# A change to a kernel

A Trainium2 kernel in Tile. Each change is traced through the code before it is run; then its result is given, and at the end why.

## The inputs

From the reference program:

~~~python
D_MODEL = 1024
BATCH = 1
SEQ = 1024
DEPTH = 2
N_MIXERS = 2
N_DIFF = (DEPTH + 1) // 2
N_GLA = DEPTH // 2
DIFF_HEADS = 8
DIFF_HEAD_DIM = 64
DIFF_V_DIM = 2 * DIFF_HEAD_DIM
DIFF_WIDTH = DIFF_HEADS * 2 * DIFF_HEAD_DIM
ROPE_THETA = 10000.0
Q_BLOCK = 128
LAMBDA_INIT_STD = 0.1
GLA_HEADS = 4
GLA_KEY_DIM = D_MODEL // 2
GLA_VAL_DIM = D_MODEL
GLA_DK = GLA_KEY_DIM // GLA_HEADS
GLA_DV = GLA_VAL_DIM // GLA_HEADS
GLA_GATE_RANK = 16
GLA_GATE_TEMP = 16.0
GLA_CHUNK = 64
D_FF = 2816
CONV_WIDTH = 3
NORM_EPS = 1e-6
kernel_name = 'hybrid_diffattn_gla_convffn'
_drawn_inputs = setup_inputs
def setup_inputs(seed: int = 0) -> dict:
    key = jax.random.key(seed)
    ks = jax.random.split(key, 20)
    f32 = jnp.float32
    def w(k, shape, fan_in):
        return jax.random.normal(k, shape, f32) * (fan_in ** -0.5)
    def gain(k, shape):
        return 1.0 + 0.01 * jax.random.normal(k, shape, f32)
    return {
        'x': jax.random.normal(ks[0], (BATCH, SEQ, D_MODEL), f32),
        'norm_mix': gain(ks[1], (DEPTH, D_MODEL)),
        'norm_ffn': gain(ks[2], (DEPTH, D_MODEL)),
        'norm_final': gain(ks[3], (D_MODEL,)),
        'diff_w_qkv': w(ks[4], (N_DIFF, D_MODEL, 3 * DIFF_WIDTH), D_MODEL),
        'diff_w_o': w(ks[5], (N_DIFF, DIFF_WIDTH, D_MODEL), DIFF_WIDTH),
        'diff_lambda': LAMBDA_INIT_STD * jax.random.normal(ks[6], (N_DIFF, 4, DIFF_HEAD_DIM), f32),
        'diff_subln': gain(ks[7], (N_DIFF, DIFF_V_DIM)),
        'gla_w_in': w(ks[8], (N_GLA, D_MODEL, 2 * GLA_KEY_DIM + 2 * GLA_VAL_DIM), D_MODEL),
        'gla_w_a1': w(ks[9], (N_GLA, D_MODEL, GLA_GATE_RANK), D_MODEL),
        'gla_w_a2': w(ks[10], (N_GLA, GLA_GATE_RANK, GLA_KEY_DIM), GLA_GATE_RANK),
        'gla_b_a': 0.1 * jax.random.normal(ks[11], (N_GLA, GLA_KEY_DIM), f32),
        'gla_norm': gain(ks[12], (N_GLA, GLA_DV)),
        'gla_w_o': w(ks[13], (N_GLA, GLA_VAL_DIM, D_MODEL), GLA_VAL_DIM),
        'ffn_w_up': w(ks[14], (DEPTH, D_MODEL, 2 * D_FF), D_MODEL),
        'ffn_conv_w': w(ks[15], (DEPTH, CONV_WIDTH, 2 * D_FF), CONV_WIDTH),
        'ffn_conv_b': 0.01 * jax.random.normal(ks[16], (DEPTH, 2 * D_FF), f32),
        'ffn_w_down': w(ks[17], (DEPTH, D_FF, D_MODEL), D_FF),
    }
def setup_inputs(seed=0):
    import zlib
    import numpy as np
    out = dict(_drawn_inputs(seed))
    spreads = {}
    factors = {'norm_mix': 3.114,
     'norm_ffn': 5.679,
     'norm_final': 35.906,
     'diff_subln': 5.497,
     'gla_norm': 64.0,
     'ffn_conv_b': 5.743,
     'gla_b_a': 2.875}
    for name, (base, spread) in spreads.items():
        noise = np.random.default_rng([zlib.crc32(name.encode()), seed]).standard_normal(out[name].shape)
        drawn = base * np.exp(spread * noise) if base else spread * noise
        out[name] = __import__('jax').numpy.asarray(drawn.astype(out[name].dtype))
    for name, factor in factors.items():
        out[name] = (out[name] * factor).astype(out[name].dtype)
    return out
~~~

## The kernel

This version passes the check below. Parts that the changes do not touch are left out, as marked.

~~~python
import math
from contextlib import ExitStack, contextmanager, nullcontext
import numpy as np
import concourse.bass as bass
import concourse.tile as tile
from concourse import mybir
from concourse._compat import with_exitstack
F32 = mybir.dt.float32
F32R = mybir.dt.float32r
I32 = mybir.dt.int32
AF = mybir.ActivationFunctionType
ALU = mybir.AluOpType
PSUM = bass.MemoryType.PSUM
DRAM = bass.MemoryType.DRAM
P = 128
D = 1024
T = 1024
NT = T // P
KT = D // P
EPS = 1e-6
HEADS = 8
ROPE_THETA = 10000.0
LAMBDA_INIT = 0.8 - 0.6 * math.exp(-0.3 * 0)
NEG = -1.0e30
GH = 4
DK = 128
DV = 256
CH = 128
NCH = T // CH
LEVELS = (64, 32, 16, 8, 4, 2, 1)
FF = 2816
NF = FF // P
UNITS = (0, 1, 1, 0, 1, 1, 1, 1)
UNITS_LAST = (1, 1, 1, 1, 1, 1, 1, 2)
UNITS_FIRST = (0, 0, 1, 1, 1, 1, 1, 1)
@with_exitstack
def trunk(ctx, tc, x, norm_mix, norm_ffn, norm_final, wqk, wv, w_o, lam_in, subln,
# ... lines 38 to 40 left out
    const = ctx.enter_context(tc.tile_pool(name="const", bufs=1))
    wpool = ctx.enter_context(tc.tile_pool(name="wpool", bufs=2))
    small = ctx.enter_context(tc.tile_pool(name="small", bufs=4))
    slots = ctx.enter_context(tc.tile_pool(name="slots", bufs=1))
    psb = ctx.enter_context(tc.tile_pool(name="psb", bufs=2, space=PSUM))
    psm = ctx.enter_context(tc.tile_pool(name="psm", bufs=4, space=PSUM))
    dram = ctx.enter_context(tc.tile_pool(name="dram", bufs=1, space=DRAM))
    ident = const.tile([P, P], F32, name="ident")
    ones_f = const.tile([P, P], F32, name="ones_f")
    nc.vector.memset(ones_f, 1.0)
    ones = const.tile([P, P], F32R, name="ones")
    nc.vector.tensor_copy(ones, ones_f)
    mhalf = const.tile([P, 1], F32, name="mhalf")
    nc.vector.memset(mhalf, -0.5)
    XH = const.tile([P, KT, T], F32R, name="XH")
    XL = const.tile([P, KT, T], F32R, name="XL")
    o_scr = dram.tile([2 * HEADS, P, T], F32, name="o_scr")
    h_scr = dram.tile([NT, P, D], F32, name="h_scr")
    r_scr = dram.tile([2, NT, P, D], F32, name="r_scr")
    g_scr = dram.tile([2, NF, P, T], F32, name="g_scr")
    def f32(ap):
        return ap.bitcast(F32)
    def slot(i, name, dt=F32, shape=None):
        return slots.tile(shape or [P, 1024], dt, name=name, tag=f"s{i}")
    class Ring:
        def __init__(self, ids, dt=F32):
            self.ids, self.n, self.dt = ids, 0, dt
        def __call__(self, name, shape=None, dt=None):
            i = self.ids[self.n % len(self.ids)]
            self.n += 1
            return slot(i, name, dt or self.dt, shape)
    def mm_ps(name):
        return psm.tile([P, 512], F32, name=name, tag="mm")
    def big_ps(name):
        return psb.tile([P, 1024], F32, name=name, tag="big")
    last_load = []
    def staged(src):
        st = wpool.tile([P, 1024], F32, name="st", tag="st", bufs=3)
        last_load.append(nc.sync.dma_start(st, src))
        return st
    order, loaded = [], []
    def prefetch(eng_lo=None):
        while len(loaded) < 2 and order and order[0] is not None:
            s = order.pop(0)
            loaded.append((s, split_w(s, eng_lo)))
    def load_w(src, eng_lo=None):
        prefetch(eng_lo)
        s, w = loaded.pop(0)
        assert str(s) == str(src), (s, src)
        return w
    def split_w(src, eng_lo=None):
        st = staged(src)
        hi, lo = (wpool.tile([P, 1024], F32R, name="w" + z, tag="w" + z, bufs=2) for z in "hl")
        nc.scalar.copy(hi, st)
        (eng_lo or nc.gpsimd).tensor_tensor(lo, st, f32(hi), op=ALU.subtract)
        return hi, lo
    def split(st, ih, il, name, eng_lo=None):
        h, lo = slot(ih, name + "h", F32R), slot(il, name + "l", F32R)
        nc.scalar.copy(h, st)
        (eng_lo or nc.gpsimd).tensor_tensor(lo, st, f32(h), op=ALU.subtract)
        return h, lo
    queue = []
    @contextmanager
    def in_order(new=False):
        with tc.issue_after(queue[-1]) if queue and not new else nullcontext():
            yield
        queue[:] = [next(i for i in reversed(nc.cur_bb.bb.instructions) if i.engine == mybir.EngineType.PE)]
    def mm3(ps, ah, al, bh, bl, first, last, **kw):
        nc.tensor.matmul(ps, lhsT=ah, rhs=bh, start=first, stop=False, **kw)
        nc.tensor.matmul(ps, lhsT=ah, rhs=bl, start=False, stop=False, **kw)
        nc.tensor.matmul(ps, lhsT=al, rhs=bh, start=False, stop=last, **kw)
    def project_T(ps, w, hf):
        wh, wl = (z.rearrange("p (k c) -> p k c", k=KT) for z in w)
        for k in range(KT):
            mm3(ps, wh[:, k, :], wl[:, k, :], XH[:, k, half(hf)], XL[:, k, half(hf)],
                k == 0, k == KT - 1)
    def project_tok(ps, w2, t):
        for k in range(KT):
            wh, wl = (z.rearrange("p (k c) -> p k c", k=4) for z in w2[k // 4])
            tok = slice(t * P, (t + 1) * P)
            mm3(ps, XH[:, k, tok], XL[:, k, tok], wh[:, k % 4, :], wl[:, k % 4, :],
                k == 0, k == KT - 1)
    def half(hf):
        return slice(512 * hf, 512 * hf + 512)
    def load_gain(src):
        return staged(src.broadcast_to([P, D]))
    def norm_rs(src, squares):
        ss = small.tile([P, 1], F32, name="ss")
        nc.scalar.activation(squares, src, AF.Square, accum_out=ss)
        ms = small.tile([P, 1], F32, name="ms")
        nc.vector.tensor_scalar(ms, ss, 1.0 / D, EPS, op0=ALU.mult, op1=ALU.add)
        rs = small.tile([P, 1], F32, name="rs")
        nc.gpsimd.tensor_tensor(rs, ms, mhalf, op=ALU.pow)
        return rs
    def norm_scale(src, hn, gain):
        rs = norm_rs(src, hn)
        nc.vector.scalar_tensor_tensor(hn, src, rs, gain, op0=ALU.mult, op1=ALU.mult)
        return hn
    def norm_halves(src, hn, gain):
        ss = small.tile([P, 2], F32, name="ss2")
# ... lines 141 to 143 left out
        ms = small.tile([P, 1], F32, name="ms")
        nc.vector.scalar_tensor_tensor(ms, ss[:, 0:1], EPS, ss[:, 1:2], op0=ALU.add, op1=ALU.add)
        rs = small.tile([P, 1], F32, name="rs")
# ... lines 147 to 151 left out
    def norm_to_X(hn, t):
        for g in range(2):
            pt = mm_ps("pt")
            for j in range(4):
                k = 4 * g + j
                nc.tensor.transpose(pt[:, j * P:(j + 1) * P], hn[:, k * P:(k + 1) * P], ident)
            pv = pt.rearrange("p (a b) -> p a b", a=4)
            dst = (slice(None), slice(4 * g, 4 * g + 4), slice(t * P, (t + 1) * P))
            nc.scalar.copy(XH[dst], pv)
            nc.vector.tensor_tensor(XL[dst], pv, f32(XH[dst]), op=ALU.subtract)
    class Blocks:
        def __init__(self, layer):
            self.tmp = TMP[layer]
            self.s = {n: [[slot(S_SLOTS[layer][n][2 * z + i], f"{n}{z}{i}", F32R, [P, 2, 512]) for i in range(2)]
                          for z in range(2)] for n in ("S2", "S3", "S4")}
        def parts(self, n):
            if n in self.s:
                return [[(2 * i, z) for i, z in enumerate(p)] for p in self.s[n]]
            d, tok = {"A11": (0, 0), "A12": (4, 0), "A22": (4, 1), "S1": (0, 1)}[n]
            return [[(0, X[:, d:d + 4, half(tok)])] for X in (XH, XL)]
        def operand(self, n, z, k):
            views = self.parts(n)[z]
            first, v = views[k // 2 if len(views) == 2 else 0]
            return v[:, k - first, :]
        def put(self, n, src, t):
            pt = mm_ps("pt")
            for k in range(4):
                nc.tensor.transpose(pt[:, k * P:(k + 1) * P], src[:, k * P:(k + 1) * P], ident)
            pv = pt.rearrange("p (a b) -> p a b", a=4)
            tok = slice(t * P, (t + 1) * P)
            for (k, hi), (_, lo) in zip(*self.parts(n)):
                ks = pv[:, k:k + hi.shape[1], :]
                nc.scalar.copy(hi[:, :, tok], ks)
                nc.vector.tensor_tensor(lo[:, :, tok], ks, f32(hi[:, :, tok]), op=ALU.subtract)
        def first_row(self, h0, t):
            for i, n in enumerate(("A11", "A12")):
                self.put(n, h0[:, half(i)], t)
        def sums(self, h0, h1, t):
            a11, a12, a21, a22 = h0[:, half(0)], h0[:, half(1)], h1[:, half(0)], h1[:, half(1)]
            s3 = slot(self.tmp, "tmp")[:, half(t % 2)]
            eng = nc.vector if t == 3 else nc.gpsimd
            nc.gpsimd.tensor_tensor(s3, a11, a21, op=ALU.subtract)
            eng.tensor_tensor(a21, a21, a22, op=ALU.add)
            eng.tensor_tensor(a11, a21, a11, op=ALU.subtract)
            nc.gpsimd.tensor_tensor(a12, a12, a11, op=ALU.subtract)
            return (("A22", a22), ("S2", a11), ("S3", s3), ("S1", a21), ("S4", a12))
        def others(self, blocks, t):
            for n, src in blocks:
                self.put(n, src, t)
    waiting = []
    def flush(lag=0):
        while len(waiting) > lag:
            norm_to_X(*waiting.pop(0))
    def split_rows(src, i):
        hl = slot(i, "hl", F32R, [P, 2, 512])
        nc.vector.tensor_copy(hl[:, 0, :], src)
        nc.vector.tensor_tensor(hl[:, 1, :], src, f32(hl[:, 0, :]), op=ALU.subtract)
        return hl
    def rstd_rows(hl, y, tmp, n):
        ss = mm_ps("ssp")
        nc.tensor.matmul(ss, lhsT=ones, rhs=hl[:, 0, :], start=True, stop=False)
        nc.tensor.matmul(ss, lhsT=ones, rhs=hl[:, 1, :], start=False, stop=True)
        nc.vector.tensor_scalar(tmp, ss, 1.0 / n, EPS, op0=ALU.mult, op1=ALU.add)
        nc.scalar.activation(y, tmp, AF.Ln)
        nc.scalar.activation(y, y, AF.Exp, scale=-0.5)
        nc.vector.scalar_tensor_tensor(tmp, tmp, -0.5, y, op0=ALU.mult, op1=ALU.mult)
        nc.vector.tensor_tensor(tmp, tmp, y, op=ALU.mult)
        nc.vector.scalar_tensor_tensor(y, tmp, 1.5, y, op0=ALU.add, op1=ALU.mult)
    def accumulate_tiles(res, ts, pairs):
        ps = [mm_ps("pacc") for _ in range(2 * len(ts))]
        for n, ((gh, gl), (wh, wl)) in enumerate(pairs):
            for i, p in enumerate(ps):
                tok, dh = slice(ts[i // 2] * P, (ts[i // 2] + 1) * P), i % 2
                mm3(p, gh[:, tok], gl[:, tok], wh[:, half(dh)], wl[:, half(dh)],
                    n == 0, n == len(pairs) - 1)
        for i, p in enumerate(ps):
            r, dh = res[ts[i // 2]], i % 2
            nc.vector.tensor_tensor(r[:, half(dh)], p, r[:, half(dh)], op=ALU.add)
    def accumulate_tile(res, t, pairs):
        for dh in range(2):
            ps = mm_ps("pacc")
            for n, ((gh, gl), (wh, wl)) in enumerate(pairs):
                tok = slice(t * P, (t + 1) * P)
                mm3(ps, gh[:, tok], gl[:, tok], wh[:, half(dh)], wl[:, half(dh)],
                    n == 0, n == len(pairs) - 1)
            nc.vector.tensor_tensor(res[t][:, half(dh)], ps, res[t][:, half(dh)], op=ALU.add)
    RES = ((0, 1, 2, 3, 20, 21, 4, 5), (0, 1, 18, 3, 4, 5, 19, 20))
    G_SLOTS = ({0: (8, 9), 1: (10, 12), 2: (11, 22), 3: (23, 24), 4: (25, 14), 5: (10, 12), 6: (13, 26), 7: (6, 7)},
               {0: (8, 9), 1: (26, 10), 2: (2, 21), 3: (27, 12), 4: (11, 13), 5: (26, 10), 6: (24, 25), 7: (22, 23)})
    W_SLOTS = ({4: (15, 16), 5: (8, 9)}, {2: (14, 15), 3: (16, 17), 5: (8, 9)})
    HN = ((2, 4, 3), (18, 19, 3))
    TMP = (5, 20)
    HN2 = ((3, 4, 5), (3, 19, 20))
    S_SLOTS = ({"S2": (14, 15, 16, 17), "S3": (18, 19, 22, 25), "S4": (11, 24, 23, 27)},
               {"S2": (14, 15, 16, 17), "S3": (6, 7, 2, 21), "S4": (12, 13, 27, 11)})
    UP_W = ((0, 20, 10, 12, 13, 26, 6), (0, 4, 26, 10, 24, 25, 22))
    UP_T = (7, 23)
    UP_C = ((8, 9, 7), (8, 9, 23))
    UP_U = ((4, 3, 5), (19, 3, 20))
    UP_R = ((1, 21), (1, 5))
    UP_R2 = ((2,), (18,))
    RES2 = ((14, 15, 16, 17, 18, 19, 22, 11), (14, 15, 16, 17, 6, 7, 2, 12))
    DOWN = (((0, 20, 10, 12), (13, 26, 6, 25), (24, 23, 27, 2), (1, 21, 8, 9)),
            ((0, 4, 26, 10), (24, 25, 22, 21), (13, 27, 11, 18), (1, 5, 8, 9)))
    class OutProjection:
        def __init__(self, layer, w_out, base, res_src):
            self.layer = layer
            self.slots, self.w_slots = G_SLOTS[layer], W_SLOTS[layer]
            self.w_out, self.base, self.res_src = w_out, base, res_src
            self.res, self.g, self.pairs = [None] * NT, {}, {}
            self.raw, self.late = {}, []
        def put(self, k, cols, y):
            if k not in self.g:
                ih, il = self.slots[k]
                self.g[k] = slot(ih, "gh", F32R), slot(il, "gl", F32R)
            gh, gl = self.g[k]
            nc.scalar.copy(gh[:, cols], y)
            nc.vector.tensor_tensor(gl[:, cols], y, f32(gh[:, cols]), op=ALU.subtract)
        def stage(self, k):
            if k not in self.g and k not in self.raw:
                self.raw[k] = [staged(o_scr[self.base + k])] + ([staged(self.w_out[k])] if k in self.w_slots else [])
        def prepare(self, ks):
            for k in ks:
                self.stage(k)
                g = self.g.get(k)
                if g is None:
                    g = split(self.raw[k].pop(0), *self.slots[k], "g", None if k == 2 else nc.vector)
                if k in self.w_slots:
                    w = split(self.raw[k].pop(0) if k in self.raw else staged(self.w_out[k]), *self.w_slots[k], "w")
                else:
                    w = load_w(self.w_out[k])
                self.pairs[k] = g, w
# ... lines 284 to 286 left out
            def load(t):
                self.res[t] = slot(RES[self.layer][t], f"res{t}")
                nc.sync.dma_start(self.res[t], self.res_src(t))
            def begin():
                with tc.issue_after(last_load[-1].ins):
                    for t in early:
                        load(t)
                self.prepare((0, 1))
            def unit(t):
                if t in late:
                    load(t)
                accumulate_tile(self.res, t, [self.pairs[0], self.pairs[1]])
                if t == early[-1]:
                    self.stage(2)
                if t == late[0]:
                    self.prepare((2,))
# ... lines 303 to 321 left out
            def tile(t):
                with in_order():
                    accumulate_tile(res, t, pairs)
                nc.sync.dma_start(r_scr[layer, t], res[t])
                return norm_rs(res[t], big_ps("squares"))
            def scale(t, rs):
                h = hn("hn")
                nc.vector.scalar_tensor_tensor(h, res[t], rs, gain, op0=ALU.mult, op1=ALU.mult)
                if t % 4 < 2:
                    res[t + 2] = slot(RES[layer][t], f"res{t + 2}")
                    nc.sync.dma_start(res[t + 2], r_scr[layer, t + 2])
                return h
# ... lines 334 to 350 left out
            def last():
                with in_order():
                    X.others(blocks, 3)
            return X, last
    class UpWeights:
        def __init__(self, layer):
            self.layer, self.raw, self.n, self.w = layer, {}, 0, {}
        def start(self):
            self.fetch(0)
            r1 = self.raw[0][0]
            self.block(0, "B11", r1[:, half(0)])
            self.block(0, "B21", r1[:, half(1)])
        def fetch(self, f):
            raw = self.raw[f] = [wpool.tile([P, 1024], F32, name="st", tag="st", bufs=3) for _ in range(3 if f else 2)]
            nc.sync.dma_start(raw[0], wup[self.layer, f])
            nc.sync.dma_start(raw[1], wup[self.layer, NF + f])
        def block(self, f, n, src):
            i, places = self.n % 11, UP_W[self.layer]
            self.n += 1
            tag = "w" + "hl"[(i - 7) % 2]
            w = (slot(places[i], f"uw{i}", F32R) if i < 7 else
                 wpool.tile([P, 1024], F32R, name=tag, tag=tag, bufs=2))
            nc.scalar.copy(w[:, half(0)], src)
            nc.gpsimd.tensor_tensor(w[:, half(1)], src, f32(w[:, half(0)]), op=ALU.subtract)
            self.w[f, n] = w
# ... lines 376 to 389 left out
        def others(self, f):
            _, r2, t = self.raw.pop(f)
            self.block(f, "T1", t[:, half(0)])
            self.block(f, "B22", r2[:, half(0)])
            self.block(f, "T4", t[:, half(1)])
    def ffn(layer, X, last_blocks, up, gain_src, after):
        cv = const.tile([P, 2 * NF, 4], F32, name="cv", tag="cv")
# ... lines 397 to 399 left out
        def product(ps, f, a, b, first):
            w = up.w.pop((f, b))
            with in_order():
                for k in range(4):
                    hi, lo = (slice(z * 512 + k * P, z * 512 + (k + 1) * P) for z in range(2))
                    mm3(ps, w[:, hi], w[:, lo], X.operand(a, 0, k), X.operand(a, 1, k),
                        first and k == 0, k == 3, skip_group_check=not first)
        U = {}
        def begin(f):
            x, y, rv = mm_ps("ps_x"), mm_ps("ps_y"), r_ring("rv")
            cg, cu = c_ring("cg"), c_ring("cu")
            product(x, f, "A11", "B11", True)
            nc.scalar.copy(rv[:, one], x)
            if f:
                third(f - 1)
            product(y, f, "A12", "B21", True)
            nc.vector.tensor_tensor(cg[:, one], y, rv[:, one], op=ALU.add)
            U[f] = x, rv, cg, cu
        def middle(f):
            x, rv, cg, cu = U[f]
            z = big_ps("ps_z")[:, one]
            U[f] += z,
            r2 = r2_ring("r2")[:, one]
            product(x, f, "S2", "T2", False)
            nc.scalar.copy(rv[:, two], x)
            product(z, f, "S3", "T3", True)
            product(x, f, "S1", "T1", False)
            nc.scalar.copy(r2, x)
            nc.vector.tensor_tensor(cu[:, two], z, r2, op=ALU.add)
        def third(f):
            x, _, _, cu, _ = U[f]
            product(x, f, "S4", "B22", False)
            nc.scalar.copy(cu[:, one], x)
# ... lines 433 to 470 left out
        def places(f):
            n = f % 6
            if n < 4:
                return [slot(i, z, F32R) for i, z in zip(DOWN[layer][n], ("gh", "gl", "wdh", "wdl"))]
            return [z[:, 2 * (n - 4) + i, :] for i in range(2) for z in (XH, XL)]
        def down(f):
            gh, gl, wh, wl = places(f)
            for hi, lo, src in ((wh, wl, wdn[layer, f]), (gh, gl, g_scr[layer, f])):
                st = staged(src)
                nc.scalar.copy(hi, st)
                nc.gpsimd.tensor_tensor(lo, st, f32(hi), op=ALU.subtract)
            pairs[f] = (gh, gl), (wh, wl)
        groups = [(0, 1), (2, 3, 4)] + [(f, f + 1) for f in range(5, NF - 3, 2)]
        assert groups[-1][-1] == NF - 4
# ... lines 485 to 504 left out
    def rope_stack_units(h, st, parts=False):
        roped, vt = [temps("qr"), temps("kr")], temps("vt")
        sh = slot(12, "sh")
        QL = slot(9 + 2 * (h % 2), "ql", F32R)
        QH = [slot(4 * (h % 2) + m, f"qh{m}", F32R) for m in range(2)]
        KS = [slot(4 * (h % 2) + 2 + m, f"ks{m}", F32R) for m in range(2)]
        vh, vl = (slot(18 + i, "v" + "hl"[i], F32R) for i in range(2))
        st[h] = QH, QL, KS, vh, vl
        W = {}
        lo, up = slice(0, 64), slice(64, 128)
        def rope(s, hf):
            ps = mm_ps("psq")
            project_T(ps, W[s], hf)
            cols = half(hf)
            nc.vector.stream_shuffle(sh[:, cols], ps, [(i + 16) % 32 for i in range(32)])
            r = roped[s][:, cols]
            nc.vector.tensor_tensor(r, ps, st["cos"][:, cols], op=ALU.mult)
            nc.gpsimd.tensor_tensor(sh[:, cols], sh[:, cols], st["sin"][:, cols], op=ALU.mult)
            nc.gpsimd.tensor_tensor(r, r, sh[:, cols], op=ALU.add)
        def dma(dst, src):
            nc.sync.dma_start(f32(dst), f32(src))
        def stack_q():
            nc.scalar.copy(QH[0], roped[0])
            nc.gpsimd.tensor_tensor(QL, roped[0], f32(QH[0]), op=ALU.subtract)
            dma(QH[1][up], QH[0][up])
            dma(QH[1][lo], QH[0][up])
            dma(QH[0][up], QH[0][lo])
        def stack_k():
            kl = slot(12, "kl", F32R)
            nc.scalar.copy(KS[0], roped[1])
            nc.gpsimd.tensor_tensor(kl, roped[1], f32(KS[0]), op=ALU.subtract)
            dma(KS[1][up], KS[0][up])
            dma(KS[1][lo], kl[up])
            dma(KS[0][up], kl[lo])
        def value(hf):
            ps = mm_ps("psv")
            project_T(ps, W[2], hf)
            nc.scalar.copy(vt[:, half(hf)], ps)
        def value_T():
            for g in range(2):
                ps = mm_ps("psw")
                for j in range(4):
                    nc.tensor.transpose(ps[:, j * P:(j + 1) * P], vt[:, (4 * g + j) * P:(4 * g + j + 1) * P], ident)
                nc.scalar.copy(vh[:, half(g)], ps)
                nc.vector.tensor_tensor(vl[:, half(g)], ps, f32(vh[:, half(g)]), op=ALU.subtract)
        def load(s):
            W[s] = load_w((wqk[2 * h], wqk[2 * h + 1], wv[h])[s], nc.vector if h == 0 else None)
        if parts:
            return load, rope, stack_q, stack_k, value, value_T
        return [lambda: (load(0), rope(0, 0)), lambda: rope(0, 1),
                lambda: (load(1), rope(1, 0), stack_q()), lambda: rope(1, 1),
                lambda: (load(2), value(0), stack_k()), lambda: value(1), value_T]
    def attention_consts(st):
        nc.scalar.preload_act_table_set("natural_log_exp_and_others")
        for name, i, src in (("cos", 20, cos_t), ("sin", 21, sin_t), ("mask", 22, causal)):
            st[name] = slot(i, name)
            nc.sync.dma_start(st[name], src)
        sub = const.tile([P, 1], F32, name="sub")
        nc.sync.dma_start(sub, subln)
        nc.vector.tensor_scalar(sub, sub, 1.0 - LAMBDA_INIT, None, op0=ALU.mult)
        lv = slot(23, "lv")[:, :256].rearrange("p (a b) -> p a b", a=4)
        nc.sync.dma_start(lv, lam_in.broadcast_to([P, 256]).rearrange("p (a b) -> p a b", a=4))
        lp = slot(24, "lp")[:, :64]
        ls = const.tile([P, 2], F32, name="ls")
        lam = const.tile([P, 1], F32, name="lam")
        for i in range(2):
            nc.vector.tensor_tensor(lp, lv[:, 2 * i, :], lv[:, 2 * i + 1, :], op=ALU.mult)
            nc.vector.tensor_reduce(ls[:, i:i + 1], lp, axis=mybir.AxisListType.X, op=ALU.add)
        nc.scalar.activation(ls, ls, AF.Exp)
        nc.vector.tensor_tensor(lam, ls[:, 0:1], ls[:, 1:2], op=ALU.subtract)
        nc.vector.tensor_scalar(lam, lam, LAMBDA_INIT, None, op0=ALU.add)
        st["sub"], st["lam"] = sub, lam
    def attention(st, proj, value_T):
        def p_place(h, i):
            a = (23, 24)[(h + i // 4 * (i + 1)) % 2]
            return a if i > 3 else (a, 25, 47 - a, a)[i]
        a_ring = Ring([14, 15, 16, 17], F32R)
        def scores(h, i):
            w = (i + 1) * P
            QH, QL, KS, _, _ = st[h]
            qt = slice(i * P, (i + 1) * P)
            rc = small.tile([P, 2], F32, name="rc")
            sums = small.tile([P, 2], F32, name="sums")
            places = (p_place(h, i),) if w <= 512 else (p_place(h, i), 25)
            s, p = [big_ps("s_ps") for _ in places], [slot(n, f"p{m}") for m, n in enumerate(places)]
            if w <= 512:
                s, p = ([z[0], z[0][:, 512:]] for z in (s, p))
            parts = ((0, w),) if w <= 512 else ((0, 256), (256, 384)) if w == 640 else ((0, 512), (512, w - 512))
            if w == 640:
                s = [z[:, 256:] for z in s]
            for m in range(2):
                for c, n in parts:
                    nc.tensor.matmul(s[m][:, c:c + n], lhsT=QH[m][:, qt], rhs=KS[m][:, c:c + n],
                                     start=True, stop=False)
            for c, n in parts:
                for m in range(2):
                    rows = slice(64 * m, 64 * m + 64)
                    nc.tensor.matmul(s[m][:, c:c + n], lhsT=QL[rows, qt], rhs=KS[m][rows, c:c + n],
                                     start=False, stop=True)
            for m in range(2):
                s_ps, pm = s[m], p[m]
                nmax = small.tile([P, 1], F32, name="nmax")
                nc.vector.tensor_tensor_reduce(
                    out=pm[:, :w], in0=s_ps[:, :w], in1=st["mask"][:, T - w:], scale=-0.125,
                    scalar=3.0e38, op0=ALU.add, op1=ALU.min, accum_out=nmax)
                nc.scalar.activation(pm[:, :w], pm[:, :w], AF.Exp, bias=nmax, scale=-1.0,
                                     accum_out=sums[:, m:m + 1])
            nc.vector.reciprocal(rc, sums)
            p1, p2 = p
            (nc.vector if i == NT - 1 else nc.gpsimd).tensor_scalar(p2[:, :w], p2[:, :w], rc[:, 1:2], st["lam"],
                                                                    op0=ALU.mult, op1=ALU.mult)
            nc.vector.scalar_tensor_tensor(p1[:, :w], p1[:, :w], rc[:, 0:1], p2[:, :w],
                                           op0=ALU.mult, op1=ALU.subtract)
            return p1
        aT = {}
        def transposes(h, i, a):
            g, b = divmod(i, 2)
            if b == 0:
                aT[h, g] = [[a_ring("a" + z, [P, 4, 256]) for z in "hl"] for _ in range(g // 2 + 1)]
            for j0 in range(0, i + 1, 4):
                n = min(4, i + 1 - j0)
                pt = mm_ps("pta")
                for j in range(j0, j0 + n):
                    nc.tensor.transpose(pt[:, (j - j0) * P:(j - j0 + 1) * P], a[:, j * P:(j + 1) * P], ident)
                pv = pt.rearrange("p (a b) -> p a b", a=4)[:, :n, :]
                ah, al = (z[:, :n, b * P:(b + 1) * P] for z in aT[h, g][j0 // 4])
                nc.scalar.copy(ah, pv)
                nc.vector.tensor_tensor(al, pv, f32(ah), op=ALU.subtract)
        oT = {}
        def values(h, g):
            if g % 2 == 0:
                oT[h] = mm_ps("oT")
            o = oT[h][:, (g % 2) * 256:(g % 2) * 256 + 256]
            vh, vl = st[h][3:]
            nj = 2 * g + 2
            for j in range(nj):
                ah, al = aT[h, g][j // 4]
                q0 = P if j == nj - 1 else 0
                js = slice(j * P, (j + 1) * P)
                mm3(o[:, q0:], vh[:, js], vl[:, js], ah[:, j % 4, q0:], al[:, j % 4, q0:],
                    j == 0, j == nj - 1)
            if g % 2 == 1:
                finish(h, g // 2)
        def finish(h, hf):
            o = oT[h]
            a = slot(13, "sq", F32, [P, 2, 512])
            nc.scalar.activation(a[:, 0, :], o, AF.Square)
            on = slot(27, "on")[:, :512]
            nc.scalar.mul(on, o, st["sub"])
            hl = split_rows(a[:, 0, :], 26)
            def rest():
                y = a[:, 1, :]
                rstd_rows(hl, y, a[:, 0, :], P)
                nc.vector.tensor_tensor(y, on, y, op=ALU.mult)
                if h == HEADS - 1:
                    proj.put(h, half(hf), y)
                else:
                    nc.sync.dma_start(o_scr[h, :, half(hf)], y)
            later.append(rest)
        pend, later = [], []
        def drain():
            while pend:
                h, i, a = pend.pop(0)
                transposes(h, i, a)
                if i % 2 == 1:
                    values(h, i // 2)
        for h in range(HEADS):
            units = rope_stack_units(h + 1, st) if h + 1 < HEADS else proj.first_units()
            next_v = units.pop() if h + 1 < HEADS else None
            for i in range(NT):
                a = scores(h, i)
                for _ in range((UNITS, UNITS_FIRST, UNITS_LAST)[0 if 0 < h < HEADS - 1 else 1 if h == 0 else 2][i]):
                    if units:
                        units.pop(0)()
                while later:
                    later.pop(0)()
                drain()
                if i == 0 and value_T is not None:
                    value_T()
                pend.append((h, i, a))
            for u in units:
                u()
                while later:
                    later.pop(0)()
            if h + 1 == HEADS:
                drain()
                proj.late = later
            value_T = next_v
    def gla(proj):
        masks = slot(23, "masks", I32, [P, len(LEVELS), P])
        st0 = wpool.tile([P, 1024], F32, name="st", tag="st", bufs=3).bitcast(I32)
        mv = st0[:, :len(LEVELS) * P].rearrange("p (a b) -> p a b", a=len(LEVELS))
        nc.sync.dma_start(mv, lvl_mask)
        nc.gpsimd.tensor_copy(masks, mv)
        gn = const.tile([P, 2], F32, name="gn")
        nc.sync.dma_start(gn, gnorm)
        ba = const.tile([P, GH], F32, name="ba")
        nc.sync.dma_start(ba, gba)
        a2s = wpool.tile([P, 1024], F32, name="st", tag="st", bufs=3)[:, :GH * DK]
        for i in range(P // 16):
            nc.sync.dma_start(a2s[16 * i:16 * i + 16], ga2)
        a2 = slot(25, "a2", F32R)[:, :GH * DK]
        nc.vector.tensor_copy(a2, a2s)
        nc.vector.tensor_tensor(a2[64:128], a2s[64:128], f32(a2[64:128]), op=ALU.subtract)
        z1 = slot(22, "z1", F32R)
        q, k, b, vs, sr, fac = {}, {}, {}, {}, {}, {}
        d_ring = Ring([8, 9, 10, 11])
        def gates():
            st = wpool.tile([P, 1024], F32, name="st", tag="st", bufs=3)
            a1f = st[:, :KT * 16].rearrange("p (k c) -> p k c", k=KT)
            nc.sync.dma_start(a1f, ga1)
            a1 = wpool.tile([P, 1024], F32R, name="wh", tag="wh", bufs=2).rearrange("p (k c) -> p k c", k=KT)
            av = a1.rearrange("p k (n z c) -> p k n z c", n=4, z=2)
            for n in range(4):
                nc.vector.tensor_copy(av[:, :, n, 0], a1f)
                nc.vector.tensor_tensor(av[:, :, n, 1], a1f, f32(av[:, :, n, 0]), op=ALU.subtract)
            for hf in range(2):
                ps = mm_ps("psz")
                for kk in range(KT):
                    nc.tensor.matmul(ps, lhsT=a1[:, kk, :], rhs=XH[:, kk, half(hf)], start=kk == 0, stop=False)
                    nc.tensor.matmul(ps, lhsT=a1[:, kk, :], rhs=XL[:, kk, half(hf)], start=False, stop=kk == KT - 1)
                z = z1[:, half(hf)]
                nc.scalar.copy(z, ps)
                for n in (32, 96):
                    nc.vector.tensor_tensor(z[n:n + 32], ps[n:n + 32], f32(z[n:n + 32]), op=ALU.subtract)
        def qk_units(hd):
            q[hd], k[hd] = slot(2 * (hd % 2), "q"), slot(2 * (hd % 2) + 1, "k")
            W = {}
            def unit(s, hf):
                if hf == 0:
                    W[s] = load_w(gqk[2 * hd + s])
                ps = mm_ps("psq")
                project_T(ps, W[s], hf)
                if s == 0:
                    nc.scalar.mul(q[hd][:, half(hf)], ps, DK ** -0.5)
                else:
                    nc.scalar.copy(k[hd][:, half(hf)], ps)
                flush()
            return [lambda s=s, hf=hf: unit(s, hf) for s in range(2) for hf in range(2)]
        def r_units(hd):
            sr[hd] = [slot((26 if hd % 2 == 0 else 6) + e, "r") for e in range(2)]
            W = {}
            def unit(e, hf):
                if hf == 0:
                    W[e] = load_w(gr[2 * hd + e])
                ps = mm_ps("psr")
                project_T(ps, W[e], hf)
                nc.scalar.copy(sr[hd][e][:, half(hf)], ps)
            return [lambda e=e, hf=hf: unit(e, hf) for e in range(2) for hf in range(2)]
        def silu(hd, behind):
            with tc.issue_after(behind):
                for e in range(2):
                    last = nc.scalar.activation(sr[hd][e], sr[hd][e], AF.Silu)
            with tc.issue_after(last.ins):
                nc.scalar.preload_act_table_set("natural_log_exp_and_others")
        def v_units(hd):
            vs[hd] = [[slot(14 + 2 * i + hf, "v" + "hl"[i], F32R, [P, 4, DV]) for hf in range(2)] for i in range(2)]
            W = []
            def unit(t):
                if t == 0:
                    W.extend(load_w(gv[2 * hd + i]) for i in range(2))
                ps = mm_ps("psv")
                project_tok(ps[:, :DV], W, t)
                vh, vl = (z[t // 4][:, t % 4, :] for z in vs[hd])
                nc.scalar.copy(vh, ps[:, :DV])
                nc.vector.tensor_tensor(vl, ps[:, :DV], f32(vh), op=ALU.subtract)
            return [lambda t=t: unit(t) for t in range(NT)]
        def decay(hd):
            b[hd] = slot(4 + hd % 2, "b")
            bb, e = b[hd], slot(12, "e")
            for hf in range(2):
                ps = mm_ps("psg")
                nc.tensor.matmul(ps, lhsT=a2[:, hd * DK:(hd + 1) * DK], rhs=z1[:, half(hf)], start=True, stop=True)
                nc.scalar.activation(e[:, half(hf)], ps, AF.Abs, bias=ba[:, hd:hd + 1])
                nc.vector.tensor_scalar(bb[:, half(hf)], ps, ba[:, hd:hd + 1], 0.0, op0=ALU.add, op1=ALU.min)
            nc.scalar.activation(e, e, AF.Exp, scale=-1.0)
            nc.scalar.activation(e, e, AF.Ln, bias=1.0)
            nc.gpsimd.tensor_tensor(e, bb, e, op=ALU.subtract)
            for c in range(0, T, CH):
                nc.vector.tensor_tensor_scan(bb[:, c:c + CH], ones_f, e[:, c:c + CH], 0.0,
                                             op0=ALU.mult, op1=ALU.add)
        def chunk(z, c):
            return z[:, c * P:(c + 1) * P]
        def level_units(hd):
            acc = slot(24, "acc")
            av = acc.rearrange("p (c i) -> p c i", c=NCH)
            qq, kk, bb = q[hd], k[hd], b[hd]
            def diagonal():
                pr, ph, pl = d_ring("pr"), d_ring("ph", None, F32R), d_ring("pl", None, F32R)
                nc.gpsimd.tensor_tensor(pr, kk, qq, op=ALU.mult)
                nc.scalar.copy(ph, pr)
                nc.vector.tensor_tensor(pl, pr, f32(ph), op=ALU.subtract)
                ps = big_ps("psl")
                for hf in range(2):
                    nc.tensor.matmul(ps[:, half(hf)], lhsT=ones, rhs=ph[:, half(hf)], start=True, stop=False)
                    nc.tensor.matmul(ps[:, half(hf)], lhsT=ones, rhs=pl[:, half(hf)], start=False, stop=True)
                nc.vector.tensor_tensor(av, ps.rearrange("p (c i) -> p c i", c=NCH),
                                        ident[:, None, :].broadcast_to([P, NCH, P]), op=ALU.mult)
            def prepare(m):
                d = d_ring("d")
                def blocks(z):
                    return z.rearrange("p (n w) -> p n w", w=2 * m)
                bv, dv = blocks(bb), blocks(d)
                mid = bv[:, :, m - 1:m].broadcast_to([P, T // (2 * m), m])
                nc.vector.tensor_tensor(dv[:, :, :m], mid, bv[:, :, :m], op=ALU.subtract)
                nc.vector.tensor_tensor(dv[:, :, m:], bv[:, :, m:], mid, op=ALU.subtract)
                nc.scalar.activation(d, d, AF.Exp, scale=1.0 / 16)
                nc.gpsimd.tensor_tensor(dv[:, :, :m], dv[:, :, :m], blocks(kk)[:, :, :m], op=ALU.mult)
                nc.vector.tensor_tensor(dv[:, :, m:], dv[:, :, m:], blocks(qq)[:, :, m:], op=ALU.mult)
                return d
            def put(n, d):
                ps = big_ps("psl")
                pv, dv = (z.rearrange("p (c i) -> p c i", c=NCH) for z in (ps, d))
                ks, qs = slice(0, P - LEVELS[n]), slice(LEVELS[n], P)
                if n > 2:
                    ks = qs = slice(0, P)
                for c in range(NCH):
                    nc.tensor.matmul(pv[ks, c, qs], lhsT=dv[:, c, ks], rhs=dv[:, c, qs], start=True, stop=True)
                if n == 0:
                    nc.vector.tensor_copy(av[ks, :, qs], pv[ks, :, qs])
                else:
                    nc.vector.copy_predicated(av[ks, :, qs], masks[ks, n:n + 1, qs].broadcast_to([ks.stop, NCH, P - qs.start]),
                                              pv[ks, :, qs])
            return av, diagonal, prepare, put
        def across(hd):
            bv = b[hd].rearrange("p (c w) -> p c w", c=NCH)
            tot = bv[:, :, CH - 1:CH]
            fac[hd] = small.tile([P, NCH, 1], F32, name="fac", tag="fac", bufs=2)
            nc.scalar.activation(fac[hd], tot, AF.Exp, scale=1.0 / 16)
            kd, qd = d_ring("kd"), d_ring("qd")
            kv = kd.rearrange("p (c w) -> p c w", c=NCH)
            nc.vector.tensor_tensor(kv, tot.broadcast_to([P, NCH, CH]), bv, op=ALU.subtract)
            nc.scalar.activation(kd, kd, AF.Exp, scale=1.0 / 16)
            last = nc.scalar.activation(qd, b[hd], AF.Exp, scale=1.0 / 16)
            nc.gpsimd.tensor_tensor(k[hd], kd, k[hd], op=ALU.mult)
            nc.vector.tensor_tensor(q[hd], qd, q[hd], op=ALU.mult)
            return last.ins
        def inside(hd, av):
            EH, EL = (slot(18 + i, "e" + "hl"[i], F32R, [P, 4, 2, P]) for i in range(2))
            O = slot(20, "odd", F32R, [P, 2, 4, P])
            for src, hi, lo in ((av[:, 0::2, :], EH[:, :, 0, :], EL[:, :, 0, :]),
                                (av[:, 1::2, :], O[:, 0], O[:, 1])):
                nc.scalar.copy(hi, src)
                nc.gpsimd.tensor_tensor(lo, src, f32(hi), op=ALU.subtract)
            return EH, EL, O
        def cross(hd, A):
            EH, EL, _ = A
            ps = mm_ps("psx")
            for B in range(4):
                nc.tensor.matmul(ps[:, B * P:(B + 1) * P], lhsT=chunk(k[hd], 2 * B), rhs=chunk(q[hd], 2 * B + 1),
                                 start=True, stop=True)
            pv = ps.rearrange("p (c i) -> p c i", c=4)
            nc.scalar.copy(EH[:, :, 1, :], pv)
            nc.vector.tensor_tensor(EL[:, :, 1, :], pv, f32(EH[:, :, 1, :]), op=ALU.subtract)
            for z, own, other in ((k[hd], 0, 1), (q[hd], 1, 0)):
                zv = z.rearrange("p (n c w) -> p n c w", n=4, c=2)[:, :, own, :]
                f = fac[hd].rearrange("p (n c) w -> p n c w", c=2)[:, :, other, :]
                nc.vector.tensor_tensor(zv, zv, f.broadcast_to([P, 4, P]), op=ALU.mult)
        def key_T(hd):
            kT = [d_ring("kt", None, F32R) for _ in range(2)]
            for c0, n in ((0, 4), (4, 2)):
                ps = mm_ps("psk")
                for c in range(n):
                    nc.tensor.transpose(chunk(ps, c), chunk(k[hd], c0 + c), ident)
                cols = slice(c0 * P, (c0 + n) * P)
                nc.scalar.copy(kT[0][:, cols], ps[:, :n * P])
                nc.vector.tensor_tensor(kT[1][:, cols], ps[:, :n * P], f32(kT[0][:, cols]), op=ALU.subtract)
            return kT
        def state(hd, B, kT, S):
            ps = mm_ps("pss")
            vh, vl = vs[hd]
            for i in range(2):
                c = 2 * B + i
                mm3(ps[:, :DV], chunk(kT[0], c), chunk(kT[1], c), vh[c // 4][:, c % 4, :], vl[c // 4][:, c % 4, :],
                    i == 0, i == 1)
            if B == 0:
                nc.vector.tensor_copy(S[:, 0, :], ps[:, :DV])
            else:
                f = small.tile([P, 1], F32, name="f")
                nc.vector.tensor_tensor(f, fac[hd][:, 2 * B, :], fac[hd][:, 2 * B + 1, :], op=ALU.mult)
                nc.vector.scalar_tensor_tensor(S[:, B, :], S[:, B - 1, :], f, ps[:, :DV], op0=ALU.mult, op1=ALU.add)
        def outputs(hd, hf, A, S):
            EH, EL, O = A
            vh, vl = vs[hd]
            o = big_ps("og")
            for e in range(2):
                es = slice(e * P, (e + 1) * P)
                for B in (2 * hf, 2 * hf + 1):
                    c = 512 * e + (B % 2) * 256
                    ov = o[:, c:c + 256]
                    v = [(z[B // 2][:, (2 * B) % 4, es], z[B // 2][:, (2 * B) % 4 + 1, es]) for z in (vh, vl)]
                    mm3(ov.rearrange("p (c i) -> p c i", c=2), v[0][0], v[1][0], EH[:, B], EL[:, B], True, False)
                    mm3(ov[:, P:], v[0][1], v[1][1], O[:, 0, B, :], O[:, 1, B, :], False, B == 0)
                    if B:
                        nc.tensor.matmul(ov, lhsT=S[:, B - 1, es], rhs=q[hd][:, B * 256:B * 256 + 256],
                                         start=False, stop=True)
            return o
        def finish(hd, hf, o):
            a = slot(11 if hd == GH - 1 and hf else 12, "sq", F32, [P, 2, 512])
            nc.scalar.activation(a, o.rearrange("p (e i) -> p e i", e=2), AF.Square)
            for e in range(2):
                r = sr[hd][e][:, half(hf)]
                nc.vector.scalar_tensor_tensor(r, o[:, half(e)], gn[:, e:e + 1], r, op0=ALU.mult, op1=ALU.mult)
            nc.gpsimd.tensor_tensor(a[:, 0, :], a[:, 0, :], a[:, 1, :], op=ALU.add)
            hl = split_rows(a[:, 0, :], 13)
            return lambda: normed(hd, hf, a, hl)
        def normed(hd, hf, a, hl):
            y = a[:, 1, :]
            rstd_rows(hl, y, a[:, 0, :], DV)
            for e in range(2):
                r = sr[hd][e][:, half(hf)]
                nc.vector.tensor_tensor(r, r, y, op=ALU.mult)
                if hd == GH - 1:
                    proj.put(2 * hd + e, half(hf), r)
                else:
                    nc.sync.dma_start(o_scr[HEADS + 2 * hd + e, :, half(hf)], r)
        def run(units, n=1):
            for _ in range(n):
                if units:
                    units.pop(0)()
        for u in qk_units(0):
            u()
        nc.scalar.preload_act_table_set("natural_log_exp_and_others")
        nxt = r_units(0) + v_units(0)
        gates()
        run(nxt, 2)
        decay(0)
        for hd in range(GH):
            av, diagonal, prepare, put = level_units(hd)
            diagonal()
            ds = []
            for n, m in enumerate(LEVELS):
                ds.append(prepare(m))
                if n >= 1:
                    put(n - 1, ds[n - 1])
                run(nxt)
            put(len(LEVELS) - 1, ds[-1])
            last = hd == GH - 1
            behind = across(hd)
            A = inside(hd, av)
            silu(hd, behind)
            run(nxt)
            cross(hd, A)
            run(nxt)
            kT = key_T(hd)
            run(nxt)
            qk = [] if last else qk_units(hd + 1)
            S = slot(21, "S", F32, [P, 3, DV])
            for B in range(3):
                if B < 2:
                    run(qk)
                state(hd, B, kT, S)
            if last:
                nxt = proj.first_units()
                run(nxt, 2)
            else:
                decay(hd + 1)
                run(qk)
                nxt = r_units(hd + 1) + v_units(hd + 1)
            rest = finish(hd, 0, outputs(hd, 0, A, S))
            run(qk or nxt, 1 if qk else 2)
            rest()
            rest = finish(hd, 1, outputs(hd, 1, A, S))
            run(nxt, 4 if last else 2)
            rest()
            if last:
                run(nxt, NT)
    for h in range(HEADS):
        order += [wqk[2 * h], wqk[2 * h + 1], wv[h]]
    for layer, w_out in enumerate((w_o, g_o)):
        order += [w_out[k] for k in ((0, 1, 2, 3, 6, 7), (0, 1, 4, 6, 7))[layer]] + [None]
        if layer == 0:
            order += [gqk[0], gqk[1]]
            for hd in range(GH):
                order += [gr[2 * hd], gr[2 * hd + 1]]
                order += [gv[2 * hd], gv[2 * hd + 1]]
                order += [gqk[2 * hd + 2], gqk[2 * hd + 3]] if hd + 1 < GH else []
    st = {}
    x_ring, h_ring = Ring([14, 15, 16, 17, 0, 1, 2, 3]), Ring([4, 5, 6, 7])
    xts = []
    for t in range(NT):
        xts.append(x_ring("xt"))
        nc.sync.dma_start(xts[t], x[t * P:(t + 1) * P, :])
        if t == 0:
            nc.sync.dma_start(ident, ident_in)
            gain = load_gain(norm_mix[0:1, :])
        if t == 3:
            prefetch(nc.vector)
    attention_consts(st)
    load, rope, stack_q, stack_k, value, value_T = rope_stack_units(0, st, True)
    for t in range(NT):
        norm_to_X(norm_scale(xts[t], h_ring("hn0"), gain), t)
        if t == 3:
            load(0)
            rope(0, 0)
        if t == 5:
            load(1)
            rope(1, 0)
    rope(0, 1)
    rope(1, 1)
    stack_q()
    load(2)
    value(0)
    stack_k()
    value(1)
    proj = OutProjection(0, w_o, 0, lambda t: x[t * P:(t + 1) * P, :])
    attention(st, proj, value_T)
    up = UpWeights(0)
    X, last_blocks = proj.rest(norm_ffn[0:1, :], up)
    def keep(t, hn, res):
        nc.sync.dma_start(h_scr[t], res[t])
        waiting.append((hn, t))
    ffn(0, X, last_blocks, up, norm_mix[1:2, :], keep)
    proj2 = OutProjection(1, g_o, HEADS, lambda t: h_scr[t])
    gla(proj2)
    up = UpWeights(1)
    X, last_blocks = proj2.rest(norm_ffn[1:2, :], up)
    def store(t, hn, res):
        for cols in (half(0), half(1)) if t == NT - 1 else (slice(0, D),):
            nc.sync.dma_start(out[t * P:(t + 1) * P, cols], hn[:, cols])
    ffn(1, X, last_blocks, up, norm_final, store)
def _constants():
    f4 = np.float32
    pos = np.arange(64)
    quad, r = pos // 32, pos % 32
    freq = 16 * quad + r % 16
    inv = (1.0 / (ROPE_THETA ** (np.arange(0, 64, 2, dtype=np.float64) / 64))).astype(f4)
    ang = (np.arange(T, dtype=f4)[None, :] * inv[freq][:, None]).astype(np.float64)
    sign = np.where(r < 16, -1.0, 1.0)[:, None]
    cos = np.tile(np.cos(ang), (2, 1)).astype(f4)
    sin = np.tile(np.sin(ang) * sign, (2, 1)).astype(f4)
    causal = np.zeros((P, T), f4)
    causal[:, T - P:] = np.where(np.arange(P)[None, :] <= np.arange(P)[:, None], 0.0, NEG)
    j, i = np.arange(P)[:, None], np.arange(P)[None, :]
    masks = np.zeros((P, len(LEVELS), P), np.int32)
    for n, m in enumerate(LEVELS):
        masks[:, n, :] = (j // (2 * m) == i // (2 * m)) & (j % (2 * m) < m) & (i % (2 * m) >= m)
    return cos, sin, causal, masks, np.eye(P, dtype=f4)
def _stationary(w):
    n = w.shape[1] // P
    return np.ascontiguousarray(w.reshape(KT, P, n, P).transpose(2, 1, 0, 3)).reshape(n, P, KT * P)
def _units(w):
    s = _stationary(w)
    s[NF:] = np.concatenate([s[NF:, :, 512:], s[NF:, :, :512]], axis=2)
    return s
def _moving(w):
    n = w.shape[1] // 256
    return np.ascontiguousarray(w.reshape(2, 4, P, n, 256).transpose(3, 0, 2, 1, 4)).reshape(2 * n, P, 1024)
def _rope_order():
    pos = np.arange(64)
    quad, r = pos // 32, pos % 32
    one = np.where(r < 16, 16 * quad + r, 32 + 16 * quad + r - 16)
    return np.concatenate([one, 64 + one])
def _layout(a):
    order = _rope_order()
    wq = a["diff_w_qkv"][0]
    qk = _stationary(wq[:, :2048]).reshape(2, HEADS, P, KT, P)[..., order]
    qk = np.ascontiguousarray(qk.transpose(1, 0, 2, 3, 4)).reshape(2 * HEADS, P, 1024)
    wi = a["gla_w_in"][0]
    gqk = _stationary(wi[:, :1024]).reshape(2, GH, P, 1024)
    gqk = np.ascontiguousarray(gqk.transpose(1, 0, 2, 3)).reshape(2 * GH, P, 1024)
    cw = np.concatenate([a["ffn_conv_w"], a["ffn_conv_b"][:, None, :]], axis=1)
    cw = cw.reshape(2, 4, 2 * NF, P).transpose(0, 3, 2, 1)
    cos, sin, causal, masks, eye = _constants()
    return {
        "x": a["x"][0], "norm_mix": a["norm_mix"], "norm_ffn": a["norm_ffn"],
        "norm_final": a["norm_final"][None, :],
        "wqk": qk, "wv": _stationary(wq[:, 2048:]),
        "w_o": a["diff_w_o"][0].reshape(HEADS, P, D),
        "lam": a["diff_lambda"].reshape(1, 256),
        "subln": a["diff_subln"].reshape(P, 1),
        "gqk": gqk, "gv": _moving(wi[:, 1024:2048]), "gr": _stationary(wi[:, 2048:]),
        "ga1": a["gla_w_a1"][0].reshape(KT, P, 16).transpose(1, 0, 2),
        "ga2": a["gla_w_a2"][0], "gba": a["gla_b_a"].reshape(GH, DK).T,
        "gnorm": a["gla_norm"].reshape(2, P).T,
        "g_o": a["gla_w_o"][0].reshape(HEADS, P, D),
        "wup": np.stack([_units(w) for w in a["ffn_w_up"]]),
        "conv": cw, "wdn": a["ffn_w_down"].reshape(2, NF, P, D),
        "cos": cos, "sin": sin, "causal": causal, "masks": masks, "eye": eye,
    }
def kernel(**inputs):
    import concourse.bacc as _bacc
    from concourse.bass_utils import run_bass_kernel_spmd as _run
    nc = _bacc.Bacc("TRN2", target_bir_lowering=False, num_devices=1)
    arrays, args = {}, []
    for name, a in _layout({k: np.asarray(v) for k, v in inputs.items()}).items():
        a = np.ascontiguousarray(a)
        arrays[f"in_{name}_dram"] = a
        args.append(nc.dram_tensor(f"in_{name}_dram", a.shape, mybir.dt.from_np(a.dtype), kind="ExternalInput").ap())
    args.append(nc.dram_tensor("out_0_dram", (T, D), F32, kind="ExternalOutput").ap())
    with tile.TileContext(nc, schedule_with_timeline_sim=True) as tc:
        trunk(tc, *args)
    r = _run(nc, [arrays], core_ids=[0])
    return r.results[0]["out_0_dram"].reshape(1, T, D)
~~~

## The check

Each version is built for the chip and then run in the instruction-level simulator with its race detector on. The run must end, and the outputs must be finite and agree with the reference within bounds. A version can fail by a data race, a semaphore race, a deadlock, NaN or inf, wrong values, a read of memory that it has not written, or a refusal by the build. The simulator fills memory that was never written with NaN and refuses most reads of bytes that still belong to an earlier tile. Tile gives a tile its slot at its first write; tiles of one tag take their slots in the order in which the code first writes them, while other ready work may be reordered; a deadlock over slots is found when the kernel is built.

## Change 1, to the kernel above

~~~diff
--- before.py
+++ after.py
@@ -713,7 +713,7 @@
             st = wpool.tile([P, 1024], F32, name="st", tag="st", bufs=3)
             a1f = st[:, :KT * 16].rearrange("p (k c) -> p k c", k=KT)
             nc.sync.dma_start(a1f, ga1)
-            a1 = wpool.tile([P, 1024], F32R, name="wh", tag="wh", bufs=2).rearrange("p (k c) -> p k c", k=KT)
+            a1 = slot(10, "a1", F32R).rearrange("p (k c) -> p k c", k=KT)
             av = a1.rearrange("p k (n z c) -> p k n z c", n=4, z=2)
             for n in range(4):
                 nc.vector.tensor_copy(av[:, :, n, 0], a1f)
@@ -922,13 +922,15 @@
             for _ in range(n):
                 if units:
                     units.pop(0)()
-        for u in qk_units(0):
-            u()
+        qk = qk_units(0)
+        run(qk)
         nc.scalar.preload_act_table_set("natural_log_exp_and_others")
+        gates()
+        run(qk)
+        decay(0)
+        run(qk, 2)
         nxt = r_units(0) + v_units(0)
-        gates()
         run(nxt, 2)
-        decay(0)
         for hd in range(GH):
             av, diagonal, prepare, put = level_units(hd)
             diagonal()
~~~

### Trace

1. The diff.
- Hunk 1: `a1` in `gates()` moves from `wpool` tag "wh" (bufs=2) to `slot(10, "a1", F32R)`, tag s10 (bufs=1), with the same [P, 1024] shape. Tag s10 is shared with `d_ring` and `G_SLOTS[1][1]`.
- Hunk 2: the order becomes q half 0, preload, `gates()`, q half 1, `decay(0)`, k halves 0 and 1, then two r units. It touches XH, XL, `waiting`/`flush()`, tags "mm", "st", "wh", "wl", s22, s25, s4 and s12.

2. Unit order. `qk_units` returns (s,hf) = (0,0), (0,1), (1,0), (1,1). `run(qk)` + `run(qk)` + `run(qk, 2)` runs all four. The `load_w` sequence stays gqk[0], gqk[1], gr[0], as in `order`, so the assert holds.

3. Who writes XH and XL before `gates()` reads them? After layer 0, `keep` does `waiting.append((hn, t))`. Only `flush` calls `norm_to_X(*waiting.pop(0))`, which writes `XH[dst]` and `XL[dst]` for columns t·128 to (t+1)·128. In `unit`, `flush()` stands last, after `project_T(ps, W[s], hf)`, with lag=0.
- Old order: unit (0,0) reads columns 0:512, then `flush()` empties `waiting`. Every later read of half 1 follows it.
- New order: unit (0,0) still runs first, its `flush()` included. `gates()` then reads `XH[:, kk, half(hf)]` and `XL[:, kk, half(hf)]` for hf = 0, 1.
- Could `gates()` read half 1 holding ffn's down-projection data (`places(f)` reuses XH and XL)? `while len(waiting) > lag` with lag 0 empties the list in the first `run(qk)`, before `gates()` is traced. Tile's read-after-write edges then order the matmuls behind those copies.
How many tiles remain in `waiting` depends on left-out ffn lines; the first flush drains any number.

4. Tag s10 before `a1`. Printed earlier users are `UP_W[0][2]` and `DOWN[0][0][2]` ("wdh"), both created in ffn layer 0 and read by its matmuls. The HN rings for layer 0 are (2,4,3) and (3,4,5), and RES2[0] is (14,15,16,17,18,19,22,11). None is slot 10, so no tile held in `waiting` occupies it. The use of these rings lies in left-out lines. ffn's readers of s10 are traced before `gla` and need nothing that `gates()` produces, so `a1` gets its slot.

5. Tag s10 after `a1`. `d_ring = Ring([8, 9, 10, 11])` gives pr→8, ph→9, pl→10 in `diagonal()` for hd=0. `pl` is written after the 32 `psz` matmuls, the last readers of `a1`. `proj2` takes (26,10) for k=1 only in `first_units` at hd=3, later again. The creation order, write order and release order agree: wdh, a1, pl.

6. Is `a1` fully written? The view is k=8, n=4, z=2, c=16, giving 128 columns per k. The loop n=0..3 writes z=0 by `tensor_copy` and z=1 by the subtract, on all 128 partitions. All 1024 columns are covered, from `a1f` loaded by DMA. Both pools are SBUF, so the operand stays legal as lhsT. s10 already holds 4 KiB tiles, so space does not grow.

7. Why hunk 1 matters to tag "wh". `load_w(gqk[0])` prefetches gqk[0] and gqk[1], filling both slots. gqk[0] is still read by unit (0,1), now after `gates()`. An `a1` on "wh" would need one of those slots, but it has left that tag. Then `load_w(gqk[1])` prefetches gr[0], which needs gqk[0]'s slot. Its last reader, unit (0,1), is traced earlier. `load_w(gr[0])` prefetches gr[1] after both k units. No slot wait points forward.

8. Tag "st" (bufs=3). The order is st0, a2s, st(gqk0), st(gqk1), gates' st, st(gr0). Gates' st needs a free slot. st0 is released by the GpSimd copy to `masks`, and a2s by the two `a2` ops; all are traced earlier. `first_units` and gain tiles from left-out lines precede these in both versions.

9. `decay(0)` moved earlier. It reads `a2` (s25), `z1` (s22, written in `gates()` just before) and `ba`. It writes `b[0]` in s4 and `e` in s12. s4 may hold an hn tile (HN2[0] = 3,4,5), whose reader `norm_to_X` was traced in the first flush. `z1` on s22 follows res tile RES2[0][6], read by `keep`'s DMA in ffn. `q`, `k` in s0, s1 and `sr` in s26, s27 do not meet s4 or s12. `b[0]` does not depend on k.

10. psq, the flush's pt tiles, psz×2, psq, psg×2, psq×2, psr×2: each is read right after its matmuls, before the next is traced. Each group opens with `start=True` in its own bank; psg's ScalarE and VectorE readers are serialized by Tile's bank tracking.

11. Activation tables. The preload precedes `decay(0)`'s Abs, Exp and Ln. The Trainium skill, "ScalarE: Activation LUTs", places exp and ln in that set and copy and abs in every set, so the interleaved `scalar.mul` and `scalar.copy` need no other table.

12. Weighing. The arithmetic is unchanged; only order and one slot differ. The riskiest access is `gates()` reading half 1 of XH and XL, closed by `flush()` at the end of unit (0,0). Next is the s10 slot, closed by steps 4 and 5. The remaining risk is a slot deadlock through left-out ffn lines. The forecast is a pass.

Verdict before the run: it passes the check (chance of passing: 88 in 100).

### Result

The version passed the check. It also gave the right result on a Trainium2 chip.

## Why change 1 passed

A near version deadlocked:

~~~text
DeadlockException: Deadlock detected!
Tile wh_10695 (needed by I-10696, InstTensorCopy from kernel.py::719) is waiting for a slot of tag 'wh' (without tag= or offset=, a tile's tag is its name) of pool 'wpool' (bufs=2); all of that tag's slots are held by wh_10273, wh_10279.
Tile st_10932 (needed by I-10933, InstDMACopy from kernel.py::79) is waiting for a slot of tag 'st' (without tag= or offset=, a tile's tag is its name) of pool 'wpool' (bufs=3); all of that tag's slots are held by st_10693, st_10791, st_10855.
If the tiles on a line above must be live at the same time, raise bufs= for their tag or give some of them another tag.
[cut]
~~~

From that version to this one:

~~~diff
--- before.py
+++ after.py
@@ -714,5 +714,5 @@
             a1f = st[:, :KT * 16].rearrange("p (k c) -> p k c", k=KT)
             nc.sync.dma_start(a1f, ga1)
-            a1 = wpool.tile([P, 1024], F32R, name="wh", tag="wh", bufs=2).rearrange("p (k c) -> p k c", k=KT)
+            a1 = slot(10, "a1", F32R).rearrange("p (k c) -> p k c", k=KT)
             av = a1.rearrange("p k (n z c) -> p k n z c", n=4, z=2)
             for n in range(4):
~~~

The weak place was tag "wh" (bufs=2). `load_w(gqk[0])` leaves the split weights of gqk[0] and gqk[1] in both slots. In the new order `gates()` is traced after one q unit, while gqk[0] is still needed by q half 1 and gqk[1] by both k units.

The near version kept `a1` on "wh". Its message shows wh_10695, whose first write is a tensor copy (`nc.vector.tensor_copy(av[:, :, n, 0], a1f)`), waiting on wh_10273 and wh_10279, which by the order of `prefetch` and `load_w` are those two weights. The check's rule closes the cycle: tiles of one tag are first written in code order. The later `psq` tiles on "mm" follow `psz`, whose matmuls read `a1`, so neither weight is released. The wait on "st" is likely a consequence: st_10693 is likely the source of `a1f`, the other two likely staged weights queued for "wh" behind `a1`.

The original kernel has the same "wh" line. There all four qk units were traced before `gates()`, so gqk[1]'s slot came free without `a1`.

`a1 = slot(10, "a1", F32R)` removes the third tenant. Slot s10 lies unused between layer 0's ffn and `pl` in `diagonal()`, whose wait for the slot ends with the 32 `psz` matmuls. The chip run gave the right result.

The trace in hindsight. Step 7 decided it: both "wh" slots are full, gqk[0] is read after `gates()`, and `a1` has left the tag. It did not close the cycle through the write order on "mm", and step 12 ranked the XH/XL read above this risk. Step 4's list of earlier s10 users omits `G_SLOTS[0]` for k=1 and k=5, both (10, 12), traced before ffn. Steps 3, 4, 8 and 9 rested partly on left-out lines of `ffn`, `rest` and `first_units`. Steps 7 and 8 place the prefetch of gqk[0] and gqk[1] in `load_w(gqk[0])`; the `None` before them in `order` is removed in left-out lines, which may prefetch them earlier, and both slots are full either way. The clean build settles step 12's doubt about a slot deadlock through those lines.

To carry over. When a block is moved in between the readers of prefetched tiles, count the live tiles of each tag it allocates from against `bufs`. Then check whether the readers that would free a slot write a tile of another tag that code order places behind the moved block.
